# A change to a kernel

A Trainium2 kernel in raw Bass. Each change is traced through the code before it is run; then its result is given, and at the end why.

## The inputs

From the reference program:

~~~python
D_MODEL = 2048
BATCH = 1
SEQ = 256
DEPTH = 1
D_MIX = D_MODEL
D_POOL = D_MIX // 4
D_HYENA = 3 * D_MIX // 8
D_GMLP = D_MIX - D_POOL - D_HYENA
POOL_WINDOWS = (2, 4, 8, 16)
N_POOL_GROUPS = len(POOL_WINDOWS)
POOL_GROUP_DIM = D_POOL // N_POOL_GROUPS
HYENA_GROUP_DIM = 128
N_HYENA_GROUPS = D_HYENA // HYENA_GROUP_DIM
FILTER_BANDS = 16
FILTER_EMB = 1 + 2 * FILTER_BANDS
FILTER_HIDDEN = 64
DECAY_TARGET = 1e-2
FAST_DECAY_PCT = 0.3
SLOW_DECAY_PCT = 1.5
CHUNK = 128
GMLP_HEAD_DIM = 128
N_GMLP_HEADS = D_GMLP // GMLP_HEAD_DIM
D_IN_PROJ = D_POOL + 3 * D_HYENA + 2 * D_GMLP
D_FF = 5632
CONV_WIDTH = 3
RMS_EPS = 1e-6
LN_EPS = 1e-5
CHUNK_2 = 64
N_MEM = 256
NORM_EPS = 1e-6
NEG_INF = -1e30
A_HEADS = 8
A_HEAD_DIM = 128
A_WIDTH = A_HEADS * A_HEAD_DIM
A_LEFT_CHUNKS = 8
A_BAND = (A_LEFT_CHUNKS + 1) * CHUNK_2
REL_CLIP = 128
B_HEADS = 16
B_HEAD_DIM = 64
B_WIDTH = B_HEADS * B_HEAD_DIM
DECAY_LORA = 64
ICLR_LORA = 64
GN_EPS = 64e-5
C_HEADS = 4
C_HEAD_DIM = 256
def setup_inputs(seed=0):
    out = dict(first_inputs(seed))
    for name, value in second_inputs(seed + 1).items():
        if name != "x":
            out[name + "_2"] = value
    return out
def setup_inputs(seed=0):
    import zlib
    import numpy as np
    out = dict(_drawn_inputs(seed))
    spreads = {}
    factors = {'pool_b': 5.084,
     'hy_short_b': 6.621,
     'hy_filt_freq1': 8.0,
     'hy_filt_freq2': 8.0,
     'gm_ln_g': 2.891,
     'gm_ln_b': 7.042,
     'ffn_conv_b': 4.235,
     'a_q_g_2': 8.0,
     'a_k_g_2': 8.0,
     'b_mu_w_2': 64.0,
     'b_k_k_2': 64.0,
     'b_k_a_2': 12.271,
     'b_ln_b_2': 22.113,
     'mem_norm_g_2': 8.0,
     'c_q_g_2': 8.0,
     'c_k_g_2': 8.0,
     'a_rel_bias_2': 8.0,
     'b_w2_2': 5.691,
     'b_ln_w_2': 4.678}
    for name, (base, spread) in spreads.items():
        noise = np.random.default_rng([zlib.crc32(name.encode()), seed]).standard_normal(out[name].shape)
        drawn = base * np.exp(spread * noise) if base else spread * noise
        out[name] = jnp.asarray(drawn.astype(out[name].dtype))
    for name, factor in factors.items():
        out[name] = (out[name] * factor).astype(out[name].dtype)
    return out
~~~

## The kernel

This version passes the check below. Parts that the changes do not touch are left out, as marked.

~~~python
from contextlib import ExitStack, contextmanager
from itertools import count
import numpy as np
import concourse.bass as bass
from concourse import mybir
ALU = mybir.AluOpType
ACT = mybir.ActivationFunctionType
F32 = mybir.dt.float32
F32R = mybir.dt.float32r
AX_X = mybir.AxisListType.X
P = 128
T = 256
# ... lines 13 to 15 left out
D_HY = HY * P
FF_TILES = 5632 // P
FF_HALF = FF_TILES // 2
CHUNK = 64
NCH = T // CHUNK
# ... lines 21 to 29 left out
RING = 4
# ... lines 31 to 51 left out
NPAR = _at
# ... lines 53 to 62 left out
def const_tables():
# ... lines 64 to 66 left out
    eye = (r == c)
# ... lines 68 to 76 left out
def hyena_tables():
# ... lines 78 to 87 left out
    tt = np.linspace(0.0, 1.0, T, dtype=f32)[:, None]
# ... lines 89 to 94 left out
    decay = np.exp(-(tt * np.abs(deltas)[None, :]).astype(np.float64)).astype(f32)
    decay = decay.reshape(P, 2, D_HY)
# ... lines 97 to 122 left out
        before = {k: base.get(k, 0) + extra.get(k, 0) for k in keys}
# ... lines 124 to 132 left out
def build(nc, a):
    out_ap = a["out"]
    with ExitStack() as ctx:
# ... lines 136 to 139 left out
        banks = [ctx.enter_context(nc.psum_tensor(f"bank{i}", [P, 512], F32)) for i in range(8)]
# ... lines 141 to 144 left out
        par = sb("par", [P, NPAR])
# ... lines 146 to 154 left out
        def place(name, shape, at, dt=F32):
# ... lines 156 to 175 left out
        decay = place("decay", [P, 2, D_HY], 70 * K)
# ... lines 177 to 224 left out
        bd = {}
        at = 40 * K
# ... lines 227 to 233 left out
        decay_c = [place(f"m_decay{j}", [P, NCH, 1], 71 * K + 32 * j) for j in range(2)]
# ... lines 235 to 237 left out
        at = 80 * K
# ... lines 239 to 256 left out
        S = place("S", [P, 2, CHUNK], at)
        SA = place("SA", [P, 2, CHUNK], 19 * K)
        S_dec = place("S_dec", [P, CHUNK], at + 1024)
# ... lines 260 to 290 left out
        psum_for_dve = sem("psum_for_dve")
        psum_for_act = sem("psum_for_act")
# ... lines 293 to 338 left out
        def con_(name):
            s, n = CC[name]
            return con[:, s:s + n]
# ... lines 342 to 345 left out
        HALVES = (slice(0, 64), slice(64, P))
        STATE = (2, 6)
        OUT = (6, 2)
        def b64(bank):
            return banks[bank][:, 0:NCH * CHUNK].rearrange("p (c t) -> p c t", c=NCH)
        def upper64(bank):
            return banks[bank][:, T:T + NCH * CHUNK].rearrange("p (c t) -> p c t", c=NCH)
        def out_of(h):
            return banks[OUT[h]][HALVES[h], T:2 * T]
        def bcast(ap2d, n):
            return ap2d.unsqueeze(1).broadcast_to([P, n, ap2d.shape[1]])
# ... lines 357 to 359 left out
        def _(pool):
# ... lines 361 to 374 left out
            for c in range(4):
                cs = slice(4 * c, 4 * c + 4)
                pool.dma_start(memx[:, cs, :], a["memT"][:, cs, :]).then_inc(mem_in[c], 16)
# ... lines 378 to 383 left out
        def _(pe):
            n = Counts(pe)
            slots = count()
            def mm(out, lhsT, rhs, start=True, stop=True):
                return pe.matmul(out, lhsT, rhs, start=start, stop=stop, skip_group_check=True)
# ... lines 389 to 415 left out
            def from_dve(k=1):
                pe.wait_ge(dve_for_pe, n.next("dve", k))
            def from_act(k=1):
                pe.wait_ge(act_for_pe, n.next("act", k))
            def norm_sums(*accs, k=2):
# ... lines 421 to 424 left out
                m.then_inc(psum_for_act, 1)
# ... lines 426 to 430 left out
            mm(banks[3][0:64, 0:T], fw1[:, :], feat[:, :]).then_inc(psum_for_dve, 1)
# ... lines 432 to 434 left out
            mm(banks[3][0:64, 0:T], fw2[:, :], fh[3][:, :]).then_inc(psum_for_dve, 1)
# ... lines 436 to 438 left out
            def filter_products(c, *qs):
                for q in qs:
                    mm(banks[LAST_FILTER[c][q]][:, 0:384], by_parity(fh[3][:, :])[:, c, :],
                       fw3[:, q * 384:(q + 1) * 384]).then_inc(psum_for_dve, 1)
# ... lines 443 to 450 left out
            for tab, src in ((0, f_sum), (1, f_bwd)):
                for odd in range(2):
                    for c in range(2):
                        if tab and odd:
                            pe.wait_ge(even_kept, c + 1)
                        mm(banks[FILTER_BANKS[tab][odd][c]][:, 0:384], dft[:, tab, odd, 0:P],
                           src[:, odd, c * 384:(c + 1) * 384]).then_inc(psum_for_dve if odd else psum_for_act, 1)
# ... lines 458 to 461 left out
            for c in range(2):
                for half in range(2):
# ... lines 464 to 467 left out
                    m.then_inc(psum_for_act, 1)
# ... lines 469 to 471 left out
            for i, (f, c) in enumerate(((0, 0), (0, 1), (1, 0), (1, 1))):
# ... lines 473 to 479 left out
                m.then_inc(psum_for_dve, 1)
            group(0, h_hi, h_lo)
            from_dve(3)
            for j in range(HY):
# ... lines 484 to 487 left out
                if j % 2:
                    m.then_inc(psum_for_dve, 1)
            from_act()
            for j in range(HY):
                m = mm(banks[6][:, 0:T], con_("ones"), gv[:, j, :], j == 0, j == HY - 1)
            m.then_inc(psum_for_dve, 1)
            group(1, h_hi, h_lo)
            from_act()
            for j in range(HY):
                m = mm(banks[7][:, 0:T], con_("ones"), gsq[:, j, :], j == 0, j == HY - 1)
            m.then_inc(psum_for_act, 1)
            group(0, h_hi, h_lo)
            from_dve()
            for e in range(HY):
                for c in range(2):
                    i = 2 * c + e % 2
                    m = pe.transpose(banks[3 + e // 2][:, i * P:(i + 1) * P], gv[:, e, c * P:(c + 1) * P],
                                     con_("ident"))
                if e % 2:
                    m.then_inc(psum_for_act, 1)
# ... lines 508 to 510 left out
            for e in range(HY):
# ... lines 512 to 514 left out
                if e % 2:
                    m.then_inc(psum_for_dve, 1)
# ... lines 517 to 519 left out
            m.then_inc(psum_for_dve, 1)
# ... lines 521 to 525 left out
            tiles_in = [n.next("dve") for _ in range(8)]
            in_order = (dve_for_pe, tiles_in[1::2])
            def mean_square():
                pe.wait_ge(dve_for_pe, tiles_in[7])
                for t in range(2):
                    m = mm(banks[2][:, 0:T], con_("ones"), acc_x[:, t, :], t == 0, t == 1)
                m.then_inc(psum_for_act, 1)
            for half in range(2):
# ... lines 534 to 538 left out
                for q in range(4):
# ... lines 540 to 544 left out
                    for u in range(11):
# ... lines 546 to 551 left out
                        for kk in range(2):
                            for t in range(4):
                                o = p2(pair[t // 2])[:, t % 2, :]
                                wh, wl = wh4[:, kk, t * P:(t + 1) * P], wl4[:, kk, t * P:(t + 1) * P]
                                rh, rl = m_hi[:, 2 * u + kk, :], m_lo[:, 2 * u + kk, :]
                                mm(o, wh, rh, u == 0 and kk == 0 and t % 2 == 0, False)
                                mm(o, wh, rl, False, False)
                                m = mm(o, wl, rh, False, u == 10 and kk == 1 and t % 2 == 1)
# ... lines 560 to 562 left out
            ident = con_("ident")
            def channel_sums(src, bank=7):
                for s in range(2):
                    m = mm(banks[bank][:, 0:T], con_("ones"), src[:, s, :], s == 0, s == 1)
                m.then_inc(psum_for_act, 1)
# ... lines 568 to 570 left out
            def lora_products(*heads_):
                for j in heads_:
# ... lines 573 to 575 left out
                    mm(banks[5 + j % 2][:, 0:T], lora[64:128, j * P:(j + 1) * P], lt[64:128, :])\
                        .then_inc(psum_for_act, 1)
# ... lines 578 to 582 left out
            def values_turned(g):
# ... lines 584 to 590 left out
                m.then_inc(psum_for_act, 1)
# ... lines 592 to 596 left out
            group(MEM_BANKS[3], mh_hi, mh_lo, after={1: key_sums})
            group(MEM_BANKS[4], mh_hi, mh_lo, after={0: lora_and_keys, 1: lambda: lora_products(0, 1),
                                                     2: lambda: lora_products(2, 3), 3: lambda: lora_products(4, 5)})
            group(MEM_BANKS[5], mh_hi, mh_lo, after={0: lambda: lora_products(6, 7), 1: lambda: values_turned(0)})
# ... lines 601 to 621 stand in the diff
                if half != 1:
                    if k % 4 == 0:
                        pe.wait_ge(bank_read[bank], n.now(("fill", bank)))
                        n.next(("fill", bank))
# ... lines 626 to 629 left out
                for kk in {None: range(4), 0: range(2), 1: range(2, 4)}[half]:
                    for t in range(2):
                        wh = w_hi[slot][:, kk, t * P:(t + 1) * P]
                        wl = w_lo[slot][:, kk, t * P:(t + 1) * P]
                        rh, rl = hi[:, (k % 4) * UK + kk, :], lo[:, (k % 4) * UK + kk, :]
                        mm(o[:, t, :], wh, rh, k % 4 == 0 and kk == 0 and t == 0, False)
                        mm(o[:, t, :], wh, rl, False, False)
                        m = mm(o[:, t, :], wl, rh, False, k % 4 == 3 and kk == 3 and t == 1)
# ... lines 638 to 650 left out
                    two_halves(ones_r).then_inc(qk_sums, 1)
            def chain_of(w):
                def sa_of(c):
                    return SA[:, c % 2, :] if c else w["SA0"][:, 0, :]
# ... lines 655 to 677 stand in the diff
                        hs = HALVES[h]
# ... lines 679 to 684 stand in the diff
                state, output, solve = chain_of(chains[1 - g % 2])
                m = {name: of(t) for name, t in bd.items()}
                a_ = lambda hs, c: small["a"][hs, c * CHUNK:(c + 1) * CHUNK]
                v_ = lambda hs, c: small["v"][hs, c * CHUNK:(c + 1) * CHUNK]
                units(0)
                from_dve()
# ... lines 691 to 701 stand in the diff
                t.then_inc(psum_for_act, 1)
                units(1)
                if chain:
# ... lines 705 to 722 stand in the diff
                    from_dve()
# ... lines 724 to 732 stand in the diff
                units(3)
                if chain:
                    from_dve()
                    solve(2)
                from_dve()
                from_act()
                p, q = corners(product(b64(3), m["No"], m["Q"]), product(b64(4), m["Q"], m["No"]))
# ... lines 740 to 747 stand in the diff
                    from_dve()
                    state(2)
                    output(2)
                from_dve()
                from_act()
# ... lines 753 to 767 stand in the diff
                from_dve()
                for i, o in enumerate((0, P, 2 * P)):
                    t = pe.transpose(banks[7][:, i * P:(i + 1) * P], prb[:, o:o + P], ident)
                t.then_inc(psum_for_act, 1)
                units(6)
                if chain:
                    from_dve()
# ... lines 775 to 781 stand in the diff
                mm(banks[5][:, 0:P], av_t[:, 0, :], prt[:, 0:P])
                mm(banks[5][:, P:T], av_t[:, 0, :], prt[:, P:T], True, False)
                mm(banks[5][:, P:T], av_t[:, 1, :], prt[:, T:T + P], False, True).then_inc(psum_for_dve, 1)
# ... lines 785 to 791 stand in the diff
                    units(8)
                    if chain:
                        squares_sum()
                    from_act(2)
# ... lines 796 to 800 left out
            def squares_sum():
                from_dve()
                mm(banks[5][:, 0:T], head_r[:, :], g_hi[:, :], True, False)
                mm(banks[5][:, 0:T], head_r[:, :], g_lo[:, :], False, True).then_inc(psum_for_act, 1)
            def last_chain(units):
# ... lines 806 to 829 left out
                output(3).then_inc(psum_for_act, 1)
# ... lines 831 to 848 left out
            def scores(h):
# ... lines 850 to 854 left out
                m.then_inc(psum_for_dve, 1)
            def weights_turned(h):
# ... lines 857 to 863 left out
                m.then_inc(psum_for_act, 1)
            def attended(h):
# ... lines 866 to 870 left out
                m.then_inc(psum_for_dve, 1)
# ... lines 872 to 911 left out
        def _(sp):
            sp.dma_start(par[:, 0:KT], a["par"][:, 0:KT]).then_inc(gain_in, 16)
            for s in range(RING):
# ... lines 915 to 918 left out
                cs = slice(4 * s + 2 * (s == 0), 4 * s + 4)
                sp.dma_start(x[:, cs, :], a["xT"][:, cs, :]).then_inc(x_in[s], 16)
            sp.dma_start(con[:, :], a["con"]).then_inc(tab_in, 16)
            sp.dma_start(par[:, KT:NPAR], a["par"][:, KT:NPAR]).then_inc(tab_in, 16)
            at = RING
            for first, units in ((RING, FIRST_BLOCK - RING), (MEM_AT, 12), (FIRST_BLOCK, U_LORA), (MEM_AT + 12, 20),
                                 (FIRST_BLOCK + U_LORA, U_RA + U_C), (MEM_AT + U_MEM, U_MERGE + U_OUT)):
                with sp.Fori(0, units // RING) as i:
                    for s in range(RING):
                        sp.wait_ge(split_done, i * RING + (at + s - RING + 1))
# ... lines 929 to 937 left out
        def _(act):
# ... lines 939 to 942 left out
            def copy(out, in_, scale=1.0):
                return act.activation(out, in_, ACT.Copy, scale=scale)
            def split():
# ... lines 946 to 950 left out
                copy(w_hi[slot][:, :, :], raw[slot][:, :, :]).then_inc(hi_done, 1)
# ... lines 952 to 956 left out
            def psum(k=1):
                act.wait_ge(psum_for_act, n.next("psum", k))
            def from_dve(k=1):
                act.wait_ge(dve_for_act, n.next("dve", k))
            def to_pe(ins):
                ins.then_inc(act_for_pe, 1)
            def to_dve(ins):
                ins.then_inc(act_for_dve, 1)
            def squares(src, sq, arrived):
                for c in range(4):
                    act.wait_ge(arrived[c], 16)
                    cs = slice(4 * c, 4 * c + 4)
# ... lines 969 to 972 left out
            def high_halves(f, hi, with_units=False, quarters=range(4)):
                for c in quarters:
                    if with_units:
                        split()
                    cs = slice(4 * c, 4 * c + 4)
# ... lines 978 to 989 left out
            for quarters in ((0,), (1, 2), (3,), ()):
                split()
                for c in quarters:
                    cs = slice(4 * c, 4 * c + 4)
# ... lines 994 to 999 left out
            copy(head_r[:, :], con_("head_ones")).then_inc(ones_rounded, 1)
# ... lines 1001 to 1113 left out
            def memory_high(q, u):
                if q == 1 and u < 4:
                    cs = slice(4 * u, 4 * u + 4)
# ... lines 1117 to 1145 left out
            def keys_kept(g):
                b = mem_bank(g)
                to_pe(act.activation(msq[:, :, :], b, ACT.Square))
                copy(mk[:, 2 * g:2 * g + 2, :], b).then_inc(bank_read[MEM_BANKS[g]], 1)
# ... lines 1150 to 1153 left out
            def values_kept(g):
                copy(cpair[:, :, :], mem_bank(4 + g)).then_inc(bank_read[MEM_BANKS[4 + g]], 1)
            def values_turned(g):
                psum()
                to_pe(copy(mvt[:, :, g * 2 * P:(g + 1) * 2 * P], banks[2][:, :].rearrange("p (c t) -> p c t", c=2)))
# ... lines 1159 to 1166 left out
            to_dve(act.activation(root3[:, :], root3[:, :], ACT.Sqrt, bias=con_("eps12"), scale=1.0 / D))
# ... lines 1168 to 1186 left out
            copy(lx[:, 1:257], p2(1)[:, 0, :]).then_inc(bank_read[1], 1)
# ... lines 1188 to 1195 left out
            act.activation(spare[:, 0:1], con_("eps6"), ACT.Sigmoid)
# ... lines 1197 to 1209 left out
            to_dve(copy(spare[:, 1:2], yall[:, 0, 0:1]))
# ... lines 1211 to 1222 left out
            def flat(t):
                return t[:, :, :].rearrange("p c t -> p (c t)")
            def keep(dst, src):
                psum()
                to_pe(copy(flat(dst), src[:, 0:NCH * CHUNK]))
            ep4 = small["ep"][:, :].rearrange("p (c t) -> p c t", c=NCH)
            def heads(k, g, par):
# ... lines 1230 to 1233 left out
                if k == 3:
                    copy(small["pr"][:, 1:257], p2(0)[:, 0, :])
                    copy(small["pk"][:, 1:257], p2(0)[:, 1, :]).then_inc(bank_read[0], 1)
                if k == 7:
                    act.wait_ge(keys_ready, n.next("keys"))
                    to_dve(copy(s_hi[:, :, :], sqrk[:, :, :]))
                    copy(small["pv"][:, 1:257], p2(1)[:, 0, :])
# ... lines 1241 to 1244 left out
                if k == 11:
# ... lines 1246 to 1248 left out
                    copy(qk[:, :, :], p2(0)).then_inc(bank_read[0], 1)
                if k == 13:
                    act.wait_ge(qk_sums, n.now("qk"))
                    to_dve(act.activation(flat(qr), banks[7][:, :], ACT.Sqrt, bias=con_("eps6"), scale=1.0 / P))
                    cg_ = yall[:, 8 + g, :]
                    cg4 = cg_.rearrange("p (c t) -> p c t", c=NCH)
                    rate = float(np.exp(-0.5))
                    act.activation(decay_c[par][:, :, :], cg4[:, :, CHUNK - 1:CHUNK], ACT.Exp, scale=-rate)
                    act.activation(ep4[:, :, 1:65], cg4, ACT.Exp, scale=-rate)
                    to_dve(act.activation(small["en"][:, :], cg_, ACT.Exp, scale=rate))
                if k == 15:
                    to_pe(copy(avf[:, :], p2(1)[:, 0, :]))
                    to_dve(act.activation(az[:, :], p2(1)[:, 1, :], ACT.Tanh, scale=0.5))
            def queries(k):
                split()
                if k % 4 == 3:
# ... lines 1265 to 1267 left out
                    copy(cqs[:, 2 * h:2 * h + 2, :], p2(b)).then_inc(bank_read[b], 1)
            def late(units, par, chain=True, tail=False):
                w = chains[par]
                psum()
                copy(flat(w["Vt"]), banks[7][:, T:2 * T])
                to_pe(copy(flat(av_t), banks[7][:, 0:T]))
                units(0)
# ... lines 1275 to 1281 stand in the diff
                from_dve()
                act.activation(prb[:, 0:P], prb[:, 0:P], ACT.Exp, bias=stat[:, 2:3], accum_out=stat[:, 4:5])
                to_dve(act.activation(prb[:, P:3 * P], prb[:, P:3 * P], ACT.Exp, bias=stat[:, 3:4],
# ... lines 1285 to 1292 stand in the diff
                units(4)
                keep(bd["b3"], banks[4])
                psum()
                to_pe(copy(prt[:, :], banks[7][:, 0:3 * P]))
# ... lines 1297 to 1303 stand in the diff
                units(7)
                if tail:
                    output_root()
                    for k in range(8, 11):
# ... lines 1308 to 1321 left out
            def squared_outputs():
                psum()
                for h in range(2):
                    act.activation(small["gsq"][HALVES[h], :], out_of(h), ACT.Square)
                for h in range(2):
                    act.activation(g_hi[HALVES[h], :], out_of(h), ACT.Square)
                copy(small["o"][HALVES[0], :], out_of(0))
                to_dve(copy(small["o"][HALVES[1], :], out_of(1)))
            def output_root():
                psum()
                to_dve(act.activation(small["groot"][:, :], banks[5][:, 0:T], ACT.Sqrt, bias=con_("eps_gn"),
# ... lines 1333 to 1347 left out
            def query_roots(h):
                psum()
                act.activation(croots[:, h, :], banks[7][:, 0:T], ACT.Sqrt, bias=con_("eps6"), scale=1.0 / (2 * P))\
# ... lines 1351 to 1361 left out
            def weights_kept(h):
                psum()
                to_pe(copy(flat(cpt[h]), banks[4][:, :]))
            def y_high(c):
                to_dve(copy(ya_hi[:, 4 * c:4 * c + 4, :], yall[:, 4 * c:4 * c + 4, :]))
# ... lines 1367 to 1373 left out
            act.activation(spare[:, 0:1], con_("eps6"), ACT.Exp)
# ... lines 1375 to 1382 left out
            act.activation(spare[:, 0:1], con_("eps6"), ACT.Exp)
# ... lines 1384 to 1404 left out
            with n.loop(4, land(36) | {"unit": 36, "dve": 2, ("fill", 0): 6, ("fill", 1): 6}) as i:
                for j in range(2):
# ... lines 1407 to 1415 left out
                    to_dve(copy(mg_hi[:, bass.ds(i * 4 + 2 * j, 2), :], macc[:, :, :], 0.5))
# ... lines 1417 to 1419 left out
        def _(dve):
# ... lines 1421 to 1432 left out
            def psum(k=1):
                dve.wait_ge(psum_for_dve, n.next("psum", k))
            def from_act(k=1):
                dve.wait_ge(act_for_dve, n.next("act", k))
            def step(ins):
                ins.then_inc(dve_step, 1)
                n.next("step")
            def settle():
                dve.wait_ge(dve_step, n.now("step"))
            def to_pe(ins):
                ins.then_inc(dve_for_pe, 1)
                n.next("to_pe")
# ... lines 1445 to 1455 left out
            def tt(out, x_, y_, op):
                return dve.tensor_tensor(out, x_, y_, op)
            def stt(out, x_, s, y_, op0, op1):
                return dve.scalar_tensor_tensor(out, x_, s, y_, op0, op1)
            def ts(out, x_, s0, s1=None, op0=ALU.mult, op1=None):
                return dve.tensor_scalar(out, x_, s0, s1, op0) if op1 is None else \
                    dve.tensor_scalar(out, x_, s0, s1, op0, op1)
# ... lines 1463 to 1473 left out
            def normalised(src, gain, f, hi, lo, rt, with_units=False, quarters=range(4)):
# ... lines 1475 to 1479 left out
                for c in quarters:
# ... lines 1481 to 1484 left out
                    cs = slice(4 * c, 4 * c + 4)
# ... lines 1486 to 1542 left out
            def hyena(p):
# ... lines 1544 to 1550 left out
                last = taps([dst[:, j + s, :] for s in range(2)], b, [col("hy_w", 2 * p + s) for s in range(2)],
# ... lines 1552 to 1592 left out
            for tab, dst in enumerate((k_re, k_im)):
                for c in range(2):
                    dve.wait_ge(even_kept, 2 * tab + c + 1)
                    psum()
                    cs = slice(c * 384, (c + 1) * 384)
# ... lines 1598 to 1608 left out
            for i, (f, c) in enumerate(((0, 0), (0, 1), (1, 0), (1, 1))):
                psum()
                zr, zi = (banks[3 + 2 * (i % 2) + k][:, 0:384] for k in range(2))
                cs = slice(c * 384, (c + 1) * 384)
# ... lines 1613 to 1780 left out
            def memory_low(q, u):
# ... lines 1782 to 1785 left out
                for c in range(4):
# ... lines 1787 to 1792 left out
                    if (q, u) == MEM_LOW[c]:
                        cs = slice(4 * c, 4 * c + 4)
# ... lines 1795 to 1842 left out
            step(ts(root3[:, :], banks[2][:, 0:T], 1e-6))
# ... lines 1844 to 1860 left out
            to_act(stt(lt[:, :], lt[:, :], col("mu_wa"), lx[:, 1:T + 1], ALU.mult, ALU.add))
# ... lines 1862 to 1864 left out
            ep4 = small["ep"][:, :].rearrange("p (c t) -> p c t", c=NCH)
            def residual_normed(ts_):
                for t in ts_:
                    step(stt(x[:, t, :], x[:, t, :], col("norm_final", t), root2[:, :], ALU.mult, ALU.mult))
            a4, b4_ = (t.rearrange("p g (c t) -> p (g c) t", t=CHUNK)
                        for t in (yall[:, 8:16, :], ping[:, :, :]))
            def prefix(k):
                src, dst = ((a4, b4_), (b4_, a4))[k % 2]
                s = 1 << k
                step(tt(dst[:, :, s:CHUNK], src[:, :, s:CHUNK], src[:, :, 0:CHUNK - s], ALU.add))
                step(dve.tensor_copy(dst[:, :, 0:s], src[:, :, 0:s]))
                settle()
            def c4(t):
                return t.rearrange("p (c t) -> p c t", c=NCH)
            def flat(t):
                return t[:, :, :].rearrange("p c t -> p (c t)")
            sm = small
            shift = lambda t: (sm[t][:, 0:T], sm[t][:, 1:T + 1])
            ident4 = bcast(con_("ident64"), NCH)
            def rw_of(g):
                return lambda c: col("rwkv", g * RW_COLS + c)
            def keys_of(g):
# ... lines 1887 to 1894 left out
                step(stt(sm["r"][:, :], sm["t0"][:, :], rw(MU_R), now, ALU.mult, ALU.add))
                step(stt(sm["k0"][:, :], sm["k2"][:, :], rw(MU_K), nowk, ALU.mult, ALU.add))
                settle()
                step(ts(sm["kk"][:, :], sm["k0"][:, :], rw(K_K)))
                step(ts(sm["t0"][:, :], icl_g, 1.0, rw(K_A), ALU.subtract, ALU.mult))
                settle()
                step(tt(sm["sq"], sm["kk"][:, :], sm["kk"][:, :], ALU.mult))
                step(stt(sm["k2"][:, :], sm["t0"][:, :], 1.0, sm["k0"][:, :], ALU.add, ALU.mult))
                settle()
                stt(sm["rk"], sm["r"][:, :], rw(R_K), sm["k2"][:, :], ALU.mult, ALU.mult)\
                    .then_inc(keys_ready, 1)
                n.next("keys")
            def heads(k, g, par):
                w = chains[par]
# ... lines 1909 to 1912 left out
                if k == 8:
# ... lines 1914 to 1918 left out
                    read(stt(sm["k0"][:, :], sm["k0"][:, :], 1.0, p2(1)[:, 1, :], ALU.add, ALU.mult), 1)
                    settle()
                    step(stt(sm["v"][:, :], sm["t0"][:, :], rw_of(g)(MU_V), now, ALU.mult, ALU.add))
                if k == 10:
                    dve.wait_ge(head_sums, n.next("sums"))
                    to_act(ts(sm["sq"], banks[7][:, 0:T], 1e-24, None, ALU.max))
                    settle()
                    tt(sm["rk"], banks[7][:, T:2 * T], sm["v"][:, :], ALU.mult).then_inc(sums_read, 1)
                if k == 11:
# ... lines 1928 to 1930 left out
                    step(tt(sm["kk"][:, :], sm["kk"][:, :], sm["sq"], ALU.mult))
# ... lines 1932 to 1934 left out
                    step(tt(sm["t0"][:, :], sm["kk"][:, :], icl_g, ALU.mult))
                if k == 13:
# ... lines 1937 to 1939 left out
                    step(dve.tensor_copy(flat(w["bon"]), sm["rk"]))
                    step(dve.tensor_copy(flat(w["bz"]), sm["k0"][:, :]))
                    from_act(2)
                    step(stt(c4(sm["a"][:, :]), c4(sm["kk"][:, :]), -1.0, ep4[:, :, 0:CHUNK], ALU.mult, ALU.mult))
                    step(tt(bd["b"][:, :, :], c4(sm["t0"][:, :]), c4(sm["en"][:, :]), ALU.mult))
                    step(tt(bd["k"][:, :, :], c4(sm["k2"][:, :]), c4(sm["en"][:, :]), ALU.mult))
                    to_pe(tt(w["r"][:, :, :], c4(sm["r"][:, :]), ep4[:, :, 1:CHUNK + 1], ALU.mult))
# ... lines 1947 to 1951 left out
                return yall[:, bass.ds(i, 1), :].rearrange("p o t -> p (o t)")
            def chain_of(par):
                w, decay = chains[par], decay_c[par]
                def first_state():
# ... lines 1956 to 1966 stand in the diff
                        sent(tt(SA[hs, c % 2, :], banks[STATE[h]][hs, 0:CHUNK], w["SA0"][hs, c, :], ALU.add))
                def state(c):
                    psum()
                    settle()
                    for h, sent in ((0, step), (1, to_pe)):
                        hs = HALVES[h]
                        sent(stt(S[hs, (c + 1) % 2, :], banks[STATE[h]][hs, 0:CHUNK], decay[hs, c, :], S_dec[hs, :],
# ... lines 1974 to 1978 left out
            def normed_output(g, par):
                w = chains[par]
# ... lines 1981 to 1984 left out
                step(ts(sm["gk"][:, :], sm["gk"][:, :], rw_of(g)(LN_W), rw_of(g)(LN_B), ALU.mult, ALU.add))
                settle()
                step(tt(sm["gk"][:, :], sm["gk"][:, :], flat(w["bon"]), ALU.add))
                settle()
                step(stt(y_tile(g + 8), sm["gk"][:, :], 0.5, flat(w["bz"]), ALU.mult, ALU.mult))
            def prepares(g):
                return lambda k: heads(k, g, g % 2)
            def late(units, g, par, chain=True, prepare=None):
                w = chains[par]
                first_state, solved, state = chain_of(1 - par)
                from_act()
                read(stt(az[:, :], az[:, :], 1.0, p2(1)[:, 1, :], ALU.add, ALU.mult), 1)
# ... lines 1997 to 1999 left out
                step(tt(bd["Nt"][:, :, :], b64(3), bcast(con_("upper_in"), NCH), ALU.mult))
                step(tt(bd["Kt"][:, :, :], b64(5), bcast(con_("upper"), NCH), ALU.mult))
                psum()
                step(tt(bd["N"][:, :, :], b64(4), bcast(con_("lower_in"), NCH), ALU.mult))
                to_pe(tt(bd["No"][:, :, :], b64(4), bcast(con_("lower_out"), NCH), ALU.mult))
                settle()
                to_pe(tt(bd["Q"][:, :, :], bd["Nt"][:, :, :], ident4, ALU.add))
                step(dve.reciprocal(flat(qr), flat(qr)))
                settle()
                step(stt(qk[:, 0, :], qk[:, 0, :], col("aq_g"), qr[:, 0, :], ALU.mult, ALU.mult))
# ... lines 2010 to 2015 stand in the diff
                units(0)
                units(1)
                if chain:
                    state(1)
                settle_pe()
# ... lines 2021 to 2026 stand in the diff
                dve.wait_ge(bias_used, n.now("bias") + 1)
                step(dve.memset(prb[0:64, 64:P], NEG))
                to_pe(dve.memset(prb[0:64, P + 192:3 * P], NEG))
# ... lines 2030 to 2034 left out
                to_act(ts(stat[:, 2:4], stat[:, 0:2], -1.0))
                if chain:
                    solved(2)
# ... lines 2038 to 2050 stand in the diff
                step(ts(prb[:, 0:P], prb[:, 0:P], stat[:, 6:7]))
                to_pe(ts(prb[:, P:3 * P], prb[:, P:3 * P], stat[:, 7:8]))
                units(4)
                if chain:
# ... lines 2055 to 2057 left out
                to_pe(tt(bd["F"][:, :, :], bd["F"][:, :, :], b64(3), ALU.add))
# ... lines 2059 to 2061 left out
                to_pe(tt(bd["F"][:, :, :], bd["F"][:, :, :], b64(3), ALU.add))
                psum()
                dve.wait_ge(bank_read[1], n.now(("fill", 1)))
                step(stt(y_tile(g), banks[5][:, 0:T], 0.5, az[:, :], ALU.mult, ALU.mult))
# ... lines 2066 to 2071 left out
                if prepare:
                    for k in range(8, 13):
                        units(k)
                    if chain:
                        normed_output(g - 1, 1 - par)
# ... lines 2077 to 2079 left out
                first_state, solved, state = chain_of(par)
# ... lines 2081 to 2089 left out
                normed_output(g - 1, 1 - par)
# ... lines 2091 to 2097 left out
                normed_output(g, par)
# ... lines 2099 to 2147 left out
            def query_scaled(h):
# ... lines 2149 to 2151 left out
                for s in range(2):
                    q = cqs[:, 2 * h + s, :]
                    m = stt(q, q, col("cq_g", s), croots[:, h, :], ALU.mult, ALU.mult)
                    (step(m) if s == 0 else m.then_inc(query_normed, 1))
            def largest():
# ... lines 2157 to 2160 left out
                to_act(ts(cstat[:, 2:4], cstat[:, 0:2], -1.0 / 16))
            def softmax():
# ... lines 2163 to 2165 left out
                step(ts(cp[:, 0, :], cp[:, 0, :], cstat[:, 6:7]))
                to_pe(ts(cp[:, 1, :], cp[:, 1, :], cstat[:, 7:8]))
            def y_low_quarter(c, sent=step):
                from_act()
                cs = slice(4 * c, 4 * c + 4)
# ... lines 2171 to 2249 left out
def lay_out(v):
# ... lines 2251 to 2285 left out
    par = np.zeros((P, NPAR), np.float32)
    def put(name, cols, at=0):
# ... lines 2288 to 2317 left out
    dft, feat, decay, inv = hyena_tables()
# ... lines 2319 to 2347 left out
~~~

## The check

Each version is built for the chip and then run in the instruction-level simulator with its race detector on. The run must end, and the outputs must be finite and agree with the reference within bounds. A version can fail by a data race, a semaphore race, a deadlock, NaN or inf, wrong values, a read of memory that it has not written, or a refusal by the build. The simulator fills memory that was never written with NaN and refuses most reads of bytes that still belong to an earlier tile.

## Change 1, to the kernel above

~~~diff
--- before.py
+++ after.py
@@ -601,21 +601,22 @@
             group(MEM_BANKS[6], mh_hi, mh_lo, after={1: lambda: values_turned(1)})
             group(MEM_BANKS[7], mh_hi, mh_lo, after={1: lambda: values_turned(2)})
             def product(out, lhs, rhs):
-                return lambda hs, c: mm(out[hs, c, :], lhs(hs, c), rhs(hs, c))
+                return lambda g, c: mm(out[HALVES[g], c, :], lhs(HALVES[g], c), rhs(HALVES[g], c))
+            def across(out, lhs, rhs):
+                return lambda g, c: mm(out[HALVES[1 - g], c, :], lhs(HALVES[g], c), rhs(HALVES[g], c))
             def of(t):
                 return lambda hs, c: t[hs, c, :]
             def eye(hs, c):
                 return con_("ident64")[hs, :]
             def less_mean(hs, c):
                 return con_("center")[hs, hs]
-            def corners(*products):
-                n_, last = len(products), [None] * len(products)
-                for j in range(n_):
-                    turns = [(j, 0), ((j + 1) % n_, 1)]
-                    for c in range(NCH):
-                        for i, h in (turns if j == 0 else turns[::-1]):
-                            last[i] = products[i](HALVES[h], c)
+            def turn(*items):
+                for c in range(NCH):
+                    last = [p(g, c) for p, g in items]
                 return last
+            def corners(p, q):
+                turn((p, 0), (q, 1))
+                return turn((p, 1), (q, 0))
             part_slot = []
             def part(k, half=None, hi=h_hi, lo=h_lo, banks_of=(0, 1, 0, 1)):
                 bank = banks_of[k // 4]
@@ -655,23 +656,17 @@
                 def state(c):
                     for h in range(2):
                         hs = HALVES[h]
-                        mm(banks[STATE[h]][hs, 0:CHUNK], w["Bt"][hs, c, :], sa_of(c)[hs, :], True, False)
-                    for h in range(2):
-                        hs = HALVES[h]
-                        t = mm(banks[STATE[h]][hs, 0:CHUNK], w["Kk"][hs, c, :], w["Vt"][hs, c, :], False, True)
+                        t = mm(banks[STATE[h]][hs, 0:CHUNK], w["Bt"][hs, c, :], sa_of(c)[hs, :])
                     t.then_inc(psum_for_dve, 1)
                 def output(c):
                     cs = slice(c * CHUNK, (c + 1) * CHUNK)
                     for h in (1, 0):
                         hs = HALVES[h]
-                        mm(out_of(h)[:, cs], sa_of(c)[hs, :], w["BKb"][hs, c, :], True, False)
+                        t = mm(out_of(h)[:, cs], sa_of(c)[hs, :], w["BKb"][hs, c, :], False, not c)
                     if c:
                         for h in (1, 0):
                             hs = HALVES[h]
-                            mm(out_of(h)[:, cs], S[hs, c % 2, :], w["r"][hs, c, :], False, False)
-                    for h in (1, 0):
-                        hs = HALVES[h]
-                        t = mm(out_of(h)[:, cs], w["Vt"][hs, c, :], w["BKk"][hs, c, :], False, True)
+                            t = mm(out_of(h)[:, cs], S[hs, c % 2, :], w["r"][hs, c, :], False, True)
                     return t
                 def solve(c):
                     for h in range(2):
@@ -679,6 +674,9 @@
                         t = mm(banks[STATE[h]][hs, 0:CHUNK], w["sol"][hs, c, :], S[hs, c % 2, :])
                     t.then_inc(psum_for_dve, 1)
                 return state, output, solve
+            def values_out(w):
+                return lambda g, c: mm(out_of(1 - g)[:, c * CHUNK:(c + 1) * CHUNK], w["Vt"][HALVES[g], c, :],
+                                       w["BKk"][HALVES[g], c, :], c == 0, False)
             def late(units, g):
                 w = chains[g % 2]
                 chain = g > 0
@@ -691,11 +689,13 @@
                 if chain:
                     state(0)
                     output(0)
-                p, q = corners(product(b64(3), m["b"], a_), product(b64(5), m["k"], a_))
+                nt, kt = product(b64(3), m["b"], a_), across(b64(5), m["k"], a_)
+                n_, vt = product(b64(4), a_, m["b"]), across(upper64(7), v_, less_mean)
+                turn((nt, 0), (kt, 0), (n_, 1), (vt, 1))
+                p, q, r, _ = turn((nt, 1), (kt, 1), (n_, 0), (vt, 0))
                 p.then_inc(psum_for_dve, 1)
                 q.then_inc(psum_for_dve, 1)
-                p, q = corners(product(b64(4), a_, m["b"]), product(upper64(7), v_, less_mean))
-                p.then_inc(psum_for_dve, 1)
+                r.then_inc(psum_for_dve, 1)
                 from_act()
                 for c in range(2):
                     t = pe.transpose(banks[7][:, c * P:(c + 1) * P], avf[:, c * P:(c + 1) * P], ident)
@@ -705,18 +705,23 @@
                     from_dve()
                     solve(1)
                 from_dve()
-                p, q = corners(product(b64(3), m["Nt"], m["N"]), product(b64(4), m["N"], m["Nt"]))
+                n2, n2t = product(b64(3), m["Nt"], m["N"]), product(b64(4), m["N"], m["Nt"])
+                kk = across(upper64(5), m["k"], eye)
+                turn((n2, 0), (kk, 0), (n2t, 1))
+                p, _, q = turn((n2, 1), (kk, 1), (n2t, 0))
                 p.then_inc(psum_for_act, 1)
                 q.then_inc(psum_for_act, 1)
                 from_dve()
                 from_act()
-                p, q = corners(product(b64(5), m["Kt"], of(w["Vt"])), product(b64(7), m["b"], eye))
+                p, q = corners(across(b64(5), m["Kt"], of(w["Vt"])), product(b64(7), m["b"], of(w["r"])))
                 p.then_inc(psum_for_act, 1)
-                q.then_inc(psum_for_act, 1)
+                q.then_inc(psum_for_dve, 1)
                 from_act(2)
-                p, q = corners(product(b64(3), m["b1"], m["Q"]), product(b64(4), m["b2"], m["b1"]))
-                p.then_inc(psum_for_dve, 1)
-                q.then_inc(psum_for_act, 1)
+                n4, q2 = product(b64(4), m["b2"], m["b1"]), product(b64(3), m["b1"], m["Q"])
+                turn((n4, 1), (q2, 0))
+                p, q = turn((n4, 0), (q2, 1))
+                p.then_inc(psum_for_act, 1)
+                q.then_inc(psum_for_dve, 1)
                 units(2)
                 from_dve()
                 if chain:
@@ -724,9 +729,13 @@
                     state(1)
                     output(1)
                 from_dve()
-                from_act(3)
-                p, q = corners(product(b64(3), m["b3"], m["Q"]), product(b64(4), a_, eye))
+                from_act(2)
+                q4, at = product(b64(3), m["b3"], m["Q"]), product(b64(4), a_, eye)
+                bkk = across(upper64(5), m["k"], of(w["r"]))
+                turn((q4, 0), (bkk, 0), (at, 1))
+                p, r, q = turn((q4, 1), (bkk, 1), (at, 0))
                 p.then_inc(psum_for_dve, 1)
+                r.then_inc(psum_for_dve, 1)
                 q.then_inc(psum_for_act, 1)
                 mm(banks[7][:, 0:P], qk[:, 0, 0:P], qk[:, 1, 0:P])
                 mm(banks[7][:, P:P + T], qk[:, 0, P:T], qk[:, 1, :]).then_inc(psum_for_dve, 1)
@@ -740,8 +749,12 @@
                 p.then_inc(psum_for_dve, 1)
                 q.then_inc(psum_for_act, 1)
                 from_dve()
-                p, q = corners(product(b64(5), m["Q"], m["At"]), product(b64(7), m["Q"], m["AkV"]))
+                qat, qakv = product(upper64(7), m["Q"], m["At"]), product(b64(7), m["Q"], m["AkV"])
+                kv = across(upper64(5), of(w["Kk"]), of(w["Vt"]))
+                turn((qat, 0), (kv, 0), (qakv, 1))
+                p, r, q = turn((qat, 1), (kv, 1), (qakv, 0))
                 p.then_inc(psum_for_act, 1)
+                r.then_inc(psum_for_dve, 1)
                 q.then_inc(psum_for_act, 1)
                 units(4)
                 if chain:
@@ -753,15 +766,11 @@
                 p, q = corners(product(b64(3), m["b2"], m["b1"]), product(b64(4), m["b1"], m["b2"]))
                 p.then_inc(psum_for_act, 1)
                 q.then_inc(psum_for_act, 1)
-                from_act(2)
-                p, q = corners(product(b64(5), m["b"], of(w["r"])), product(b64(7), m["k"], of(w["r"])))
-                p.then_inc(psum_for_dve, 1)
-                q.then_inc(psum_for_dve, 1)
                 units(5)
                 if chain:
                     from_dve()
                     solve(3)
-                from_act(2)
+                from_act(4)
                 p, q = corners(product(b64(3), m["N"], m["F"]), product(b64(4), m["Nt"], m["N"]))
                 p.then_inc(psum_for_dve, 1)
                 q.then_inc(psum_for_act, 1)
@@ -775,7 +784,7 @@
                     output(3).then_inc(psum_for_act, 1)
                 from_dve()
                 from_act()
-                p, q = corners(product(b64(3), m["b3"], m["F"]), product(b64(4), m["k"], eye))
+                p, q = corners(product(b64(3), m["b3"], m["F"]), product(b64(4), m["b"], eye))
                 p.then_inc(psum_for_dve, 1)
                 q.then_inc(psum_for_act, 1)
                 from_act()
@@ -785,7 +794,9 @@
                 units(7)
                 from_dve()
                 from_act()
-                p, q = corners(product(b64(3), m["Y"], m["F"]), product(b64(4), m["F"], m["Kt"]))
+                sol, sa0 = product(b64(3), m["Y"], m["F"]), product(b64(4), m["F"], m["Kt"])
+                turn((sol, 0), (values_out(w), 0), (sa0, 1), (values_out(w), 1))
+                p, q = turn((sol, 1), (sa0, 0))
                 p.then_inc(psum_for_act, 1)
                 q.then_inc(psum_for_act, 1)
                 if g < HEADS_A - 1:
@@ -1275,7 +1286,7 @@
                 keep(bd["b1"], banks[3])
                 keep(bd["b2"], banks[4])
                 keep(bd["AkV"], banks[5])
-                keep(w["Bt"], banks[7])
+                copy(flat(w["Kk"]), banks[5][:, T:2 * T])
                 keep(bd["b3"], banks[4])
                 units(1)
                 keep(bd["At"], banks[4])
@@ -1285,8 +1296,9 @@
                                       accum_out=stat[:, 5:6]))
                 units(2)
                 keep(bd["b1"], banks[4])
-                keep(bd["Y"], banks[5])
-                keep(bd["Kt"], banks[7])
+                psum(2)
+                to_pe(copy(flat(bd["Y"]), banks[7][:, T:2 * T]))
+                to_pe(copy(flat(bd["Kt"]), banks[7][:, 0:T]))
                 units(3)
                 keep(bd["N"], banks[3])
                 keep(bd["Nt"], banks[4])
@@ -1297,7 +1309,7 @@
                 units(5)
                 if chain:
                     squared_outputs()
-                keep(w["Kk"], banks[4])
+                keep(w["Bt"], banks[4])
                 units(6)
                 keep(w["sol"], banks[3])
                 keep(w["SA0"], banks[4])
@@ -1956,11 +1968,12 @@
                     psum()
                     for h, sent in ((0, step), (1, to_pe)):
                         hs = HALVES[h]
-                        sent(ts(S[hs, 1, :], banks[STATE[h]][hs, 0:CHUNK], decay[hs, 0, :]))
+                        sent(stt(S[hs, 1, :], banks[STATE[h]][hs, 0:CHUNK], decay[hs, 0, :], w["Kk"][hs, 0, :],
+                                 ALU.mult, ALU.add))
                 def solved(c):
                     settle_pe()
                     if c < NCH - 1:
-                        step(ts(S_dec[:, :], S[:, c % 2, :], decay[:, c, :]))
+                        step(stt(S_dec[:, :], S[:, c % 2, :], decay[:, c, :], w["Kk"][:, c, :], ALU.mult, ALU.add))
                     psum()
                     for h, sent in ((0, step), (1, to_pe)):
                         hs = HALVES[h]
@@ -2010,6 +2023,8 @@
                 to_pe(stt(qk[:, 1, :], qk[:, 1, :], col("ak_g"), qr[:, 1, :], ALU.mult, ALU.mult))
                 if chain:
                     solved(1)
+                psum()
+                step(tt(w["BKb"][:, :, :], b64(7), bcast(con_("upper_eq"), NCH), ALU.mult))
                 settle_pe()
                 psum()
                 to_pe(tt(bd["Q"][:, :, :], bd["Q"][:, :, :], b64(3), ALU.add))
@@ -2021,6 +2036,8 @@
                 psum()
                 to_pe(tt(bd["Q"][:, :, :], bd["Q"][:, :, :], b64(3), ALU.add))
                 psum()
+                step(tt(w["BKk"][:, :, :], upper64(5), bcast(con_("upper_eq"), NCH), ALU.mult))
+                psum()
                 dve.wait_ge(bias_in, 16 * n.next("bias"))
                 stt(prb[:, :], banks[7][:, 0:3 * P], float(P) ** -0.5, bias_t[:, :], ALU.mult, ALU.add)\
                     .then_inc(bias_used, 1)
@@ -2038,13 +2055,12 @@
                 psum()
                 step(dve.tensor_copy(bd["b2"][:, :, :], b64(3)))
                 to_pe(tt(bd["F"][:, :, :], b64(3), ident4, ALU.add))
+                psum()
+                step(tt(w["Kk"][:, :, :], upper64(5), decay_c[par][:, :, :].broadcast_to([P, NCH, CHUNK]), ALU.mult))
                 units(2)
                 units(3)
                 if chain:
                     state(2)
-                psum(2)
-                step(tt(w["BKb"][:, :, :], b64(5), bcast(con_("upper_eq"), NCH), ALU.mult))
-                step(tt(w["BKk"][:, :, :], b64(7), bcast(con_("upper_eq"), NCH), ALU.mult))
                 from_act()
                 step(dve.reciprocal(stat[:, 6:8], stat[:, 4:6]))
                 settle()
~~~

### Trace

**1. Inventory.**
- PE helpers: `product` takes a half index. `across` writes half 1-g from half g. `turn` replaces the loop in `corners`.
- PE `state` and `output`: both drop the `Vt` product. `output` never starts a group. `values_out` is new (banks 2 and 6, upper columns).
- PE opening: `Kt` and `Vt` go across; four products interleave on banks 3, 5, 4, 7.
- PE next: `k·eye` goes to upper bank 5; `b·r` moves early to bank 7 and signals DVE; n4 precedes q2.
- PE `from_act(3)` becomes 2; `k·r` goes to upper bank 5 and signals DVE.
- PE: `Q·At` goes to upper bank 7, `Q·AkV` to lower 7, the new `kv` to upper 5.
- PE: the late `b·r`, `k·r` and one `from_act(2)` go; the next becomes `from_act(4)`. `Bt` takes `Kk`'s old slot.
- PE ending: `values_out` joins the last products.
- ACT: copies `Kk` from upper bank 5 without an increment; `psum(2)` for Y and Kt; `Bt` kept late.
- DVE: S and S_dec add `w["Kk"]`; `BKb`, `BKk` and scaled `Kk` are made at new points.

**2. Are the swapped halves consistent?** After `across`, half 1-g of Kt, Vt, Kk and BKk holds head g. AkV is `across(Kt, Vt)`: half g holds head 1-g, and the output lands in half 1-g, back in place. `kv` does the same. `values_out` reads half g (head 1-g) and writes `out_of(1 - g)`. BKb, Q, At, F and Bt stay straight. Every use of a swapped tensor swaps back.

**3. Algebra.** The old state was decay·(Bt·SA + Kk·Vt + S). The new one is decay·psum + S_dec, with S_dec = decay·S + `w["Kk"]`, where `w["Kk"]` = decay·(Kk·Vt). At c=0 `first_state` adds `w["Kk"][hs, 0, :]`. Chunks 1 and 2 take it in `solved` under `c < NCH - 1`; chunk 3 needs no next state. `kv`'s output partition is the key channel, the one decay indexes. The values agree.

**4. PSUM bits for the outputs.** `output` now uses start False everywhere. `values_out` at c=0 starts: g=0 clears bank 2, partitions 64-127; g=1 clears bank 6, partitions 0-63. By the Trainium skill's PSUM page, a start clears the whole bank only on the quadrants written. c=1..3 then find clear bits and overwrite, and `output(0..3)` adds. STATE sits in bank 2 partitions 0-63 and bank 6 partitions 64-127, so its starts do not clear these bits. The printed products between use banks 0, 1, 3, 4, 5 and 7.

**5. Could `values_out` overwrite outputs ACT has not read?** Number ACT's `to_pe` in `late`: 1 Vt/av_t, 2 b1, 3 b2, 4 AkV, 5 b3, 6 At, 7 b1, 8 Y, 9 Kt, 10 N, 11 Nt, 12 b3, 13 prt, 14 Bt, 15 sol, 16 SA0. PE waits: 1; (2) to 3; (2) to 5; 6; 7; (4) to 11; 12; 13; then the `from_act()` before sol is 14. `squared_outputs` precedes `keep(w["Bt"], banks[4])` on ACT's strict FIFO, and each reader feeds the same in-order engine. Number 14 therefore closes the overwrite, and it shows the changed counts match.

**6. Row tiles.** Different row tiles of one tiling mode may not hit one bank and quadrant together. Within each `product` or `across`, a quadrant gets one row tile. In the first turn: bank 3 row 0/col 0, bank 5 row 0/col 1, bank 4 row 1/col 1, bank 7 row 1/col 0. The second turn takes the opposite halves. `values_out` reaches `out_of(h)` from row 1-h while `output` uses row h; for a following `late`, waits for sol and SA0 stand between. `last_chain`'s lines are left out.

**7. psum_for_act.** PE sends: av/Vt, n2, n2t, AkV, n4, at, Q·No, qat, qakv, then two more products, b3, prt, output(3), Bt, sol, sa0. ACT consumes in that order; the unsignalled `Kk` copy follows AkV's wait, and `kk` was issued before AkV. Matmuls complete in program order, so its bytes have landed.

**8. psum_for_dve.** PE: state(0), nt, kt, n_, solve(1), BKb, q2, state(1), q4, bkk, scores, solve(2), No·Q, kv, state(2), solve(3). DVE: `first_state`, Nt/Kt, N, `solved(1)`, BKb, Q, `state(1)`, Q, BKk, prb, `solved(2)`, b2/F, Kk, `state(2)`. In each turn the increments at c=3 fire in list order, matching the waits. The removed `psum(2)` pairs with the two removed increments.

**9. Bank 5 reuse.** Kt is read before DVE's `to_pe` of No, which PE awaits before `kk`. AkV and `Kk` are copied before ACT number 5, awaited before `bkk`. BKk is read before the memset's `to_pe`, which is the `from_dve()` in front of `kv`. Scaled Kk is read before DVE's `to_pe(ts(prb...))`, awaited before the prb transposes and so before attention writes bank 5. Every reuse has a wait.

**10. Bank 7 reuse.** ACT number 1 frees it for `b·r`. DVE reads BKb before the second Q `to_pe`, which PE awaits before the scores. prb is formed before the memset that guards qat and qakv. ACT's `psum(2)` covers both halves before reading, avoiding an ACT read during PE writes; `from_act(4)` precedes the transposes.

**11. Does `w["Kk"]` have a conflict?** ACT writes it, PE reads it in `kv`, and DVE overwrites it after `kv`'s increment. The chain reads the other parity. PE needs BKk at `values_out`, past several later DVE `to_pe` signals. `bd["b"]` now lives until the Bt product, where `bd["k"]` lived before; DVE waits for the later attention product in bank 5 before the next group's writes.

**12. Operands and deadlock.** The stt operands have one PSUM tensor at most, fp32, with matching start partitions; the broadcast over 64 has step 0 on a read. `kv` waits only for the already awaited memset signal, and `b·r` stands behind the waits for the Q and Vt signals. No new wait points forward in the printed order. Buffer placement of the chains is left out.

**13. Weighing.** No fault follows from the printed lines. The riskiest access is `values_out` writing `out_of` ahead of the chain; `from_act()` number 14 closes the overwrite, and the quadrant-disjoint starts preserve the sums. Residual risk lies in the unprinted `last_chain` and buffer placement. The forecast is a pass.

Verdict before the run: it passes the check (chance of passing: 84 in 100).

### Result

The version passed the check. It also gave the right result on a Trainium2 chip.

## Why change 1 passed

A near version failed with a data race:

~~~text
PsumBankConflict: PSUM bank conflict (core 0): Activation READ(bank5) and the earlier PE WRITE(bank5) both use PSUM bank 5, partitions 0-31, and nothing orders them: the earlier instruction is PE instruction #10221 and engine Activation is only synchronized with PE instructions through #10206.
Prior Instruction I-6928 :  PE Matmult out=[dt.float32@bank5_set+192:[[512, 64], [1, 64]]] in=[dt.float32@m_Vt0_136_set+16576:[[256, 64], [1, 64]], dt.float32@m_Kt_129_set+16576:[[256, 64], [1, 64]]] start_tensor_calc=True stop_tensor_calc=True tile_size=(64, 64) tile_position=(64, 0)  update:S[psum_for_act]++1
[cut]
~~~

From that version to this one (the hunks that bear on the fault; 4 others are left out):

~~~diff
--- before.py
+++ after.py
@@ -1286,6 +1286,6 @@
                 keep(bd["b1"], banks[3])
                 keep(bd["b2"], banks[4])
+                keep(bd["AkV"], banks[5])
                 copy(flat(w["Kk"]), banks[5][:, T:2 * T])
-                keep(bd["AkV"], banks[5])
                 keep(bd["b3"], banks[4])
                 units(1)
~~~

The tightest place is ACT's new read of upper bank 5, `copy(flat(w["Kk"]), banks[5][:, T:2 * T])`, which has no wait of its own. It stands directly after `keep(bd["AkV"], banks[5])`, whose `psum()` waits for the last `across(b64(5), m["Kt"], of(w["Vt"]))` matmul. By then the earlier `kk` matmuls have finished too, since matmuls complete in program order, as the Trainium skill's PSUM page states.

The near version put the copy before `keep(bd["AkV"], banks[5])`. ACT had then waited only through the second of the two products `n2` and `n2t`. The message names the colliding write: Vt and Kt operands at `bank5_set+192`, chunk 3, `tile_position=(64, 0)`, with `psum_for_act` incremented. That is the last AkV matmul. It is the 15th of the 16 in `corners`, which matches #10206 plus 15 being #10221, so #10206 is very likely the last `n2t` matmul.

The columns differ (0 to 255 against 256 to 511), yet the rule is bank and 32-partition quadrant, given by both the message and the PSUM page. Swapping the two lines puts the read behind the wait. The PE's next write to bank 5, `bkk`, follows `from_act(2)`, whose second signal is the `b3` copy issued after both reads.

The trace in hindsight. The forecast was right. Step 7 decided it: "the unsignalled `Kk` copy follows AkV's wait", with `kk` issued before AkV. Step 9 closes the reverse direction by ACT number 5. The recount of ACT's sixteen signals in step 5, the waits reaching 14 before sol, and the tile positions in step 6 agree with the code. Step 13 ranked `values_out` as riskiest, while the near version broke at the bank 5 copy, which step 7 had closed. Steps 12 and 13 left buffer placement and `last_chain` open because their lines are not printed; the simulator pass shows no fault there in the checked run, and the chip run gave the right result.

To carry over. When a copy without its own wait is added for the other half of a PSUM bank, check that it stands after the wait for the last matmul into either half, since conflicts go by bank and quadrant and not by column.
